# A change to a kernel

A Trainium2 kernel in raw Bass. Each change is traced through the code before it is run; then its result is given, and at the end why.

## The inputs

From the reference program:

~~~python
D_MODEL = 1024
BATCH = 1
SEQ = 256
DEPTH = 2
DEC_BATCH = 1
DEC_SEQ = 256
PAST_LEN = 128
GRID_W = 64
Q_BLOCK = 128
ROPE_THETA = 10000.0
EPS = 1e-6
N_HEADS_A = 8
N_KV_HEADS_A = 2
HEAD_DIM_A = 64
N_HEADS_B = 8
QK_NOPE_DIM = 64
QK_ROPE_DIM = 32
V_DIM_B = 64
Q_LORA = 256
KV_LORA = 128
WIDTH_A = N_HEADS_A * HEAD_DIM_A
WIDTH_B = N_HEADS_B * V_DIM_B
D_MIX = WIDTH_A + WIDTH_B
KV_WIDTH_A = N_KV_HEADS_A * HEAD_DIM_A
D_IN = WIDTH_A + 2 * KV_WIDTH_A + Q_LORA + KV_LORA + QK_ROPE_DIM
D_FF = 2816
CONV_W = 3
N_MOD = 6
kernel_name = "hybrid_gqa_mla_convffn_encoder"
_drawn_inputs = setup_inputs
def setup_inputs(seed: int = 0) -> dict:
    key = jax.random.key(seed)
    ks = jax.random.split(key, 24)
    f32 = jnp.float32
    def nrm(k, shape, scale):
        return jax.random.normal(k, shape, f32) * scale
    def gain(k, shape):
        return 1.0 + 0.02 * jax.random.normal(k, shape, f32)
    return {
        "x_prompt": nrm(ks[0], (BATCH, SEQ, D_MODEL), 1.0),
        "x_sample": nrm(ks[1], (DEC_BATCH, DEC_SEQ, D_MODEL), 1.0),
        "c_prompt": nrm(ks[2], (BATCH, D_MODEL), 1.0),
        "c_sample": nrm(ks[3], (DEC_BATCH, D_MODEL), 1.0),
        "w_ada": nrm(ks[4], (DEPTH, D_MODEL, N_MOD * D_MODEL), 0.02),
        "b_ada": nrm(ks[5], (DEPTH, N_MOD * D_MODEL), 0.01),
        "g_attn": gain(ks[6], (DEPTH, D_MODEL)),
        "w_in": nrm(ks[7], (DEPTH, D_MODEL, D_IN), D_MODEL ** -0.5),
        "g_q_a": gain(ks[8], (DEPTH, HEAD_DIM_A)),
        "g_k_a": gain(ks[9], (DEPTH, HEAD_DIM_A)),
        "g_cq": gain(ks[10], (DEPTH, Q_LORA)),
        "w_uq": nrm(ks[11], (DEPTH, Q_LORA, N_HEADS_B * (QK_NOPE_DIM + QK_ROPE_DIM)), Q_LORA ** -0.5),
        "g_ckv": gain(ks[12], (DEPTH, KV_LORA)),
        "w_ukv": nrm(ks[13], (DEPTH, KV_LORA, N_HEADS_B * (QK_NOPE_DIM + V_DIM_B)), KV_LORA ** -0.5),
        "g_out_a": gain(ks[14], (DEPTH, WIDTH_A)),
        "g_out_b": gain(ks[15], (DEPTH, WIDTH_B)),
        "w_o": nrm(ks[16], (DEPTH, D_MIX, D_MODEL), D_MIX ** -0.5),
        "g_ffn": gain(ks[17], (DEPTH, D_MODEL)),
        "w_up": nrm(ks[18], (DEPTH, D_MODEL, 2 * D_FF), D_MODEL ** -0.5),
        "conv_w": nrm(ks[19], (DEPTH, CONV_W, 2 * D_FF), CONV_W ** -0.5),
        "conv_b": nrm(ks[20], (DEPTH, 2 * D_FF), 0.01),
        "w_down": nrm(ks[21], (DEPTH, D_FF, D_MODEL), D_FF ** -0.5),
        "g_final": gain(ks[22], (D_MODEL,)),
    }
def setup_inputs(seed=0):
    import zlib
    import numpy as np
    out = dict(_drawn_inputs(seed))
    spreads = {}
    factors = {'g_attn': 8.0,
     'g_q_a': 8.0,
     'g_k_a': 8.0,
     'g_cq': 8.0,
     'g_ckv': 6.842,
     'g_out_a': 7.082,
     'g_out_b': 7.209,
     'g_ffn': 5.532,
     'conv_b': 8.0,
     'g_final': 2.821}
    for name, (base, spread) in spreads.items():
        noise = np.random.default_rng([zlib.crc32(name.encode()), seed]).standard_normal(out[name].shape)
        drawn = base * np.exp(spread * noise) if base else spread * noise
        out[name] = __import__('jax').numpy.asarray(drawn.astype(out[name].dtype))
    for name, factor in factors.items():
        out[name] = (out[name] * factor).astype(out[name].dtype)
    return out
~~~

## The kernel

This version passes the check below. Parts that the changes do not touch are left out, as marked.

~~~python
from contextlib import ExitStack
import concourse.bass as bass
import numpy as np
from concourse import mybir
F32 = mybir.dt.float32
F32R = mybir.dt.float32r
ALU = mybir.AluOpType
ACT = mybir.ActivationFunctionType
AX_X = mybir.AxisListType.X
P = 128
D_MODEL = 1024
DEPTH = 2
SEQ = 256
NSEQ = 2
T = NSEQ * SEQ
TT = T // P
KD = D_MODEL // P
GRID_W = 64
THETA = 10000.0
EPS = 1e-6
HEADS = 8
HD = 64
KV_HEADS = 2
NOPE = 64
ROT = 32
QK_B = NOPE + ROT
Q_LORA = 256
KV_LORA = 128
D_FF = 2816
FT = D_FF // P
N_MOD = 6
C_CQ = 0
C_CKV = C_CQ + Q_LORA
C_KR = C_CKV + KV_LORA
C_Q = C_KR + ROT
C_K = C_Q + HEADS * HD
C_V = C_K + KV_HEADS * HD
D_IN = C_V + KV_HEADS * HD
CHUNKS = [(C_Q, HEADS * HD, 2), (C_CQ, Q_LORA + KV_LORA + ROT, 2), (C_K, 2 * KV_HEADS * HD, 4)]
S_CHUNK = [0, KD // 2, KD]
LAT_BANK = (2, 3, 2)
SLOT = 1024
RING = 4
GROUPS = [8, 8, 6]
S_IN = 0
S_UQ = S_IN + 10
S_UKV = S_UQ + 2
S_WO = S_UKV + 1
S_FFN = S_WO + KD
SPARE = 2
S_SPARE = S_WO + RING
S_UP, S_DOWN = [], []
_at = S_FFN
for _n in GROUPS:
    S_UP.append(_at)
    S_DOWN.append(_at + 2 * _n)
    _at += 2 * _n + KD
SLOTS = _at
assert sum(GROUPS) == FT
PC_GATTN = 0
PC_GFFN = PC_GATTN + KD
PC_GOUT = PC_GFFN + KD
PC_GCQ = PC_GOUT + KD
PC_GCKV = PC_GCQ + 2
PC_BADA = PC_GCKV + 1
PC_CW = PC_BADA + N_MOD * KD
PC_CB = PC_CW + 3 * 2 * FT
NPC = PC_CB + 2 * FT
SHIFT_A, SCALE_A, GATE_A, SHIFT_F, SCALE_F, GATE_F = range(N_MOD)
PAIRS = [("a", s, (p, p + 4)) for s in range(NSEQ) for p in range(4)]
PAIRS += [("b", s, (h, h + 1)) for s in range(NSEQ) for h in range(0, HEADS, 2)]
NP = len(PAIRS)
NA = NP // 2
def pair_tile(j):
    group, _, heads = PAIRS[j]
    return heads[0] if group == "a" else KD // 2 + heads[0] // 2
UQ_NOPE = HEADS // 2
UQ_TILES = UQ_NOPE + HEADS // 4
QR_BLOCKS = [(c, x, u) for c in range(2) for x in range(2) for u in range(2)]
N_EVENTS = 3 * KD // 2
SUM_BANK = (6, 6, 4)
GROUP_TILES = (range(TT), range(TT // 2), range(TT // 2, TT))
GROUP_AT = (0, TT, TT)
S_BANK, PT_BANK, QT_BANK, O_BANK = (0, 2), 4, 6, 7
QK_BLOCKS = [(0, 0, 8), (1, 8, 2)]
ORDER = [(0, SCALE_A), (0, SCALE_F), (0, GATE_A), (0, SHIFT_F), (0, GATE_F),
         (1, SHIFT_A), (1, SCALE_A), (1, GATE_A), (1, SCALE_F), (1, SHIFT_F), (1, GATE_F)]
READY = [(0, SCALE_A), (0, GATE_A), (0, SHIFT_F), (0, SCALE_F)] + ORDER[4:]
# ... lines 89 to 95 stand in the diff
K_PE = 2 * KD - 1
def stream(n, j):
    if n in STREAMED:
        return K_PE + KD * STREAMED.index(n) + j
    i = DVE_SLOTS.index((n, j))
    return i if i < K_PE else i + N_PE
PC_FIRST = PC_BADA + 2 * KD
HALVED = (4, 5, 6, 7, 8, 10)
def ada_half(n, q):
    return (n + q // 4) % 2
TAIL = KD - 4
N_UPD = TAIL + 2 * (KD - TAIL)
def ada_plan():
    plan = [(("first", k), k // KD, 1) for k in range(KD - 3, KD)]
    plan += [(("in", 1), 6, 2), (("in", 2), S_UQ, 1), (("in", 3), S_UQ, 1)]
    plan += [(("stream", i), S_WO - 1, 1) for i in range(N_PE)]
    plan += [(("wo", 0), S_WO, 1)]
    ups = [[1] * 8, [1, 2, 1, 2, 1, 2, 1, 1], [2, 2, 1, 1, 1, 0]]
    downs = [[0, 1, 1, 1, 1, 1, 1, 2], [0, 1, 1, 1, 1, 1, 1, 2], [0] * 8]
    for g in range(len(GROUPS)):
        plan += [(("up", g, i), S_UP[g] + 2 * i, n) for i, n in enumerate(ups[g])]
        plan += [(("down", g, m), S_DOWN[g] + m, n) for m, n in enumerate(downs[g])]
    plan = [((0,) + key, at, n) for key, at, n in plan]
    plan += [((1, "in", n), SLOTS + at, takes) for n, at, takes in ((0, 4, 2), (1, 6, 2), (2, S_UQ, 1), (3, S_UQ, 1))]
    plan += [((1, "up", 0, i), SLOTS + S_UP[0] + 2 * i, 1) for i in range(GROUPS[0])]
    return plan
ADA_PLAN = ada_plan()
ADA_TAKES = {key: n for key, _, n in ADA_PLAN}
ADA_SLOT_AT = [0] * KD + [at for _, at, n in ADA_PLAN for _ in range(n)]
N_ADA = KD * len(ORDER)
assert len(ADA_SLOT_AT) == N_ADA, len(ADA_SLOT_AT)
AHEAD = 2 * RING
def behind(k):
    at = ADA_SLOT_AT[k - ADA_RING]
    if k < KD + ADA_RING:
        return (-1, -1, RING + 1, RING + 2)[k - KD]
    attention = at - at % SLOTS + S_WO - 1
    return min(at + AHEAD, attention + RING + 1) if at <= attention else at + AHEAD
ADA_BEHIND = [behind(k) for k in range(KD, N_ADA)]
ADA_BEHIND = [max(ADA_BEHIND[:k + 1]) for k in range(len(ADA_BEHIND))]
assert ADA_BEHIND[-1] < DEPTH * SLOTS
def plan_banks(L, count):
    use = {}
    def take(key, bank):
        use[key] = (bank, count[bank])
        count[bank] += 1
    for t in range(TT):
        take(("proj", 0, t), t)
    for t in range(TT):
        take(("proj", 1, t), 4 + t)
    for b in range(2):
        take(("kv", b), b)
    for j in range(3):
        take(("lat", j), LAT_BANK[j])
    for n in range(UQ_TILES):
        take(("uq", n), 4 + n % 4)
    take("kat", 3)
    take("krt", 1)
    for t in range(TT):
        take(("val", t), 2 + t)
    for p in range(HEADS // 2):
        take(("key", p), KEY_BANKS[p])
    for m in range(TAIL):
        take(("wo", m), m)
    for i in range(N_UPD - TAIL):
        take(("wo_half", i), HALF_BANKS[i % 3])
    for g, n in enumerate(GROUPS):
        for i in range(n):
            take(("up", g, i, 0), 2 * (i % 2))
            take(("up", g, i, 1), 2 * (i % 2) + 1)
        for m in range(KD if g < len(GROUPS) - 1 else TAIL):
            take(("down", g, m), DOWN_BANKS[m])
    for i in range(N_UPD - TAIL):
        take(("down_half", i), HALF_BANKS[i % 3])
    return use
HALF_BANKS = (4, 5, 2)
DOWN_BANKS = (4, 5, 0, 5, 4, 5, 4, 5)
KEY_BANKS = (7, 4, 5, 7)
USES = [0] * 8
USE = [plan_banks(L, USES) for L in range(DEPTH)]
def encoder_kernel(nc, x_t, c_t, c_wide, w_slots, first_slots, ada_slots, params, g_qk, g_fin, tables, q_table, ident_d, y_t):
    ctx = ExitStack()
    with ctx:
        base = [16512]
        def sem(name):
            return ctx.enter_context(nc.semaphore(name))
        def put(name, shape, dt=F32, at=None):
            size = 4 * int(np.prod(shape[1:]))
            if at is None:
                at = base[0]
                base[0] += (size + 31) // 32 * 32
            return nc.alloc_sbuf_tensor_at(name, shape, dt, offset=at)
        x = put("x", [P, KD, T])
        at_h = base[0]
        h_hi = put("h_hi", [P, KD, T], F32R)
        h_lo = put("h_lo", [P, KD, T], F32R)
        at_act = base[0]
        a_hi = put("a_hi", [P, 8, T], F32R)
        a_lo = put("a_lo", [P, 8, T], F32R)
        w_raw = put("w_raw", [P, RING, SLOT])
        w_hi = put("w_hi", [P, RING, SLOT], F32R)
        w_lo = put("w_lo", [P, RING, SLOT], F32R)
        ada_raw = put("ada_raw", [P, 4, SLOT])
        c_all = put("c_all", [P, NSEQ, SLOT])
        ada_prod = put("ada_prod", [P, SLOT])
        at_proj = base[0]
        proj = put("proj", [P, TT, D_IN])
        at_o = base[0]
        o_t = put("o_t", [P, KD, T])
        rstd = put("rstd", [P, TT])
        root = put("root", [P, TT])
        ssum = put("ssum", [P, T])
        mod = put("mod", [P, DEPTH, N_MOD, KD, NSEQ])
        cact = put("cact", [P, KD, NSEQ])
        par = put("par", [P, DEPTH, NPC])
        gqk = put("gqk", [P, DEPTH, 2, HD])
        gfin = put("gfin", [P, KD])
        tab = put("tab", [P, 2, 2 * (HD + ROT)])
        ident = put("ident", [P, P])
        ones = put("ones", [P, P])
        eps = put("eps", [P, 1])
        at_cg = base[0]
        cg_sg = put("cg_sg", [P, DEPTH, 2, 2, 2, HD])
        st_lat = put("st_lat", [P, 2, 8])
        st_qk = put("st_qk", [P, 2, 40])
        st_o = put("st_o", [P, 2, 8])
        va = put("va", [P, TT, KV_HEADS, HD])
        tq = put("tq", [P, 2, SEQ])
        sel_t = put("sel_t", [P, NSEQ])
        part = put("part", [P, 2, KD, NSEQ])
        unread = put("unread", [P, 6 * DEPTH + 1])
        assert base[0] <= nc.sbuf_usable_end, base[0]
        qn = put("qn", [P, HEADS // 2, T], at=at_h)
        qr = put("qr", [P, HEADS // 2, T], at=at_h + 8192)
        kr_t = put("kr_t", [P, T], at=at_h + 16384)
        nmx = put("nmx", [P, NP, 4], at=at_h + 18432)
        rsum = put("rsum", [P, NP, 4], at=at_h + 18688)
        rinv = put("rinv", [P, NP, 4], at=at_h + 18944)
        q_t4 = put("q_t4", [P, 4, SEQ], at=at_h + 20480)
        kn = put("kn", [P, HEADS // 2, T], at=at_h + 24576)
        ga_hi = put("ga_hi", [P, KD // 2, T], F32R, at=at_proj)
        ga_lo = put("ga_lo", [P, KD // 2, T], F32R, at=at_proj + 8192)
        vb = put("vb", [P, TT, HEADS, HD], at=at_act)
        at_att = at_act + 8192
        ct_hi = put("ct_hi", [P, 2, T], F32R, at=at_att)
        ct_lo = put("ct_lo", [P, 2, T], F32R, at=at_att + 4096)
        ct_kv = put("ct_kv", [P, TT, D_IN], F32R, at=at_proj)
        spare_hi = put("spare_hi", [P, SPARE, SLOT], F32R, at=at_att)
        spare_lo = put("spare_lo", [P, SPARE, SLOT], F32R, at=at_att + 8192)
        prob = put("prob", [P, 2, 4, SEQ], at=at_att)
        prob_t = put("prob_t", [P, 2, 2, 2, SEQ], at=at_att + 8192)
        q_t = put("q_t", [P, 2, SEQ], at=at_att + 16384)
        ka_t = put("ka_t", [P, T], at=at_att + 18432)
        ssq_b = put("ssq_b", [P, T], at=at_att + 18432)
        kr_pad = put("kr_pad", [P, TT, 4, ROT], at=at_att + 20480)
        kr_cos = put("kr_cos", [P, TT, ROT], at=at_att + 22528)
        kr_tmp = put("kr_tmp", [P, TT, ROT], at=at_att + 23040)
        o_sq = put("o_sq", [P, 2, SEQ], at=at_att + 22528)
        first_raw = put("first_raw", [P, KD, SLOT], at=at_act)
        xn = put("xn", [P, 4, T], at=at_o)
        first_prod = put("first_prod", [P, SLOT], at=at_o + 8192)
        sq_x = put("sq_x", [P, 2, T], at=at_o + 10240)
        junk = put("junk", [P, 512], at=at_o)
        sq0 = put("sq0", [P, KD, T], at=at_proj)
        sq_qk = put("sq_qk", [P, TT, HEADS * HD], at=at_o)
        rope_tmp = put("rope_tmp", [P, TT, HEADS * HD], at=at_o + 8192)
        q_rot = put("q_rot", [P, 2, 2, T], at=at_o + 8192)
        sq_k = proj[:, :, C_V:C_V + P]
        c_pad = ada_prod[:, 0:KD * 32].rearrange("p (k c) -> p k c", k=KD)
        sel = sel_t[:]
        scale_bias = part[:, 1].rearrange("p k s -> p (k s)")[:, 0:KD]
        def part_sb(h):
            at = KD * 32 + h % 3 * SEQ
            return ada_prod[:, at:at + SEQ]
        def stream_sums(a):
            return ps[:, O_BANK, SEQ + a * KD * NSEQ:SEQ + (a + 1) * KD * NSEQ]
        u_sb = put("u_sb", [P, 2, 2, T], at=at_proj)
        sil = put("sil", [P, 2, T], at=at_proj + 8192)
        af = put("af", [P, 2, T], at=at_proj + 12288)
        ps = ctx.enter_context(nc.psum_tensor("ps", [P, 8, 512], F32))
        def qk_stat(r, h0, nh):
            return st_qk[:, r, :].rearrange("p (t h) -> p t h", t=TT)[:, :, h0:h0 + nh]
        cos_a = tab[:, 0, 0:2 * HD].rearrange("p (e d) -> p e d", e=2)
        sin_a = tab[:, 1, 0:2 * HD].rearrange("p (e d) -> p e d", e=2)
        def latent(part, i):
            if i == 2:
                return ct_kv[:, :, part * P:part * P + P]
            return (ct_hi, ct_lo)[part][:, i, :].rearrange("p (t c) -> p t c", t=TT)
        def latent_bank(i):
            return ps[:, LAT_BANK[i], :].rearrange("p (t c) -> p t c", t=TT)
        def cg(L):
            return cg_sg[:, L, 0]
        def sg_t(L):
            return cg_sg[:, L, 1]
        cos_b = tab[:, 0, 2 * HD:].rearrange("p (e d) -> p e d", e=2)
        sin_b = tab[:, 1, 2 * HD:].rearrange("p (e d) -> p e d", e=2)
        c_landed = sem("c_landed")
        first_landed = [sem(f"first_landed{k}") for k in range(KD)]
        columns_full = sem("columns_full")
        columns_taken = sem("columns_taken")
        vector_full = sem("vector_full")
        vector_done = sem("vector_done")
        scale_bias_ready = sem("scale_bias_ready")
        par_first_landed = sem("par_first_landed")
        par_landed = sem("par_landed")
        x_landed = [sem(f"x_landed{q}") for q in range(KD // 2)]
        sq0_ready = sem("sq0_ready")
        sq0_summed = sem("sq0_summed")
        sums0_full = sem("sums0_full")
        c_exp_ready = sem("c_exp_ready")
        c_wide_landed = sem("c_wide_landed")
        ident_landed = sem("ident_landed")
        loaded = sem("loaded")
        tables_landed = sem("tables_landed")
        tables_ready = sem("tables_ready")
        raw_landed = [sem(f"raw_landed{j}") for j in range(RING)]
        raw_free = sem("raw_free")
        first_half_hi = sem("first_half_hi")
        first_half_done = sem("first_half_done")
        hi_done = sem("hi_done")
        split_done = sem("split_done")
        slot_free = sem("slot_free")
        ada_landed = [sem(f"ada_landed{j}") for j in range(4)]
        ada_used = sem("ada_used")
        ada_streamed = sem("ada_streamed")
        c_padded = sem("c_padded")
        part_taken = sem("part_taken")
        stream_full = sem("stream_full")
        mod_ready = sem("mod_ready")
        c_all_ready = sem("c_all_ready")
        full = [sem(f"bank_full{b}") for b in range(8)]
        free = [sem(f"bank_free{b}") for b in range(8)]
        const_ready = sem("const_ready")
        ssum_ready = sem("ssum_ready")
        sums_full = sem("sums_full")
# ... lines 331 to 384 left out
        def wait_full(eng, L, key, plus=0):
            eng.wait_ge(full[bank(key)], n_use(L, key) + 1 + plus)
        def wait_free(eng, L, key, plus=0):
# ... lines 388 to 390 left out
        def event(e):
            if e < KD // 2:
                return e, slice(0, T), ga_hi[:, e, :], ga_lo[:, e, :]
# ... lines 394 to 396 left out
        def sum_view(n):
            return ps[:, SUM_BANK[n], 0:T if n == 0 else SEQ]
# ... lines 399 to 566 left out
        def _(pe):
# ... lines 568 to 608 left out
            def out_part(L, m, ks, release=0):
# ... lines 610 to 613 left out
                for k in ks:
                    last_event = k if k < KD // 2 else k + KD // 2
                    pe.wait_ge(ot_ready, N_EVENTS * L + last_event + 1)
                    last = product(ps[:, bank(("wo", m)), :], [r[:, j, k * P:k * P + P] for r in (w_hi, w_lo)],
                                   out_operand(k, slice(0, T)), k == 0, k == KD - 1, release * int(k == ks[0]))
# ... lines 619 to 677 left out
            def x_sums(q):
                pe.wait_ge(sq0_summed, q + 1)
                for g in range(4):
                    last = mm(ps[32 * g:32 * g + 32, 6, 0:T], ones[:, 0:32], sq0[:, 2 * q, :], start=q == 0,
# ... lines 682 to 692 left out
            for L in range(DEPTH):
# ... lines 694 to 754 left out
                    if t % 2 == 1:
                        last.then_inc(full[t // 2], 1)
                    if t == 2:
                        pe.wait_ge(lat_ready, L + 1)
                        for i in range(2):
                            latent_transposes(L, i)
                def key_transposes():
                    wait_free(pe, L, "kat")
                    pe.wait_ge(qk_ready, len(QK_BLOCKS) * (L + 1))
                    for t in range(TT):
                        last = nc.tensor.transpose(ps[:, bank("kat"), t * P:t * P + P], proj[:, t, C_K:C_K + P], ident[:])
                    last.then_inc(full[bank("kat")], 1)
                    wait_free(pe, L, "krt")
                    pe.wait_ge(kr_ready, L + 1)
                    for t in range(TT):
                        last = nc.tensor.transpose(ps[:, bank("krt"), t * P:t * P + P],
                                                   kr_pad[:, t].rearrange("p r d -> p (r d)"), ident[:])
                    last.then_inc(full[bank("krt")], 1)
                def fill(j):
                    pe.wait_ge(qt_ready, NA * L + j)
                    if L == 0 and j >= 3:
                        pe.wait_ge(part_taken, j - 2)
                    if j == 0:
                        key = ("uq", QT_BANK - 4)
                        pe.wait_ge(free[QT_BANK], n_use(L, key) + 1)
                    for r in range(FILLS[L]):
                        _, s, heads = PAIRS[j + r]
                        for q in range(2):
                            last = nc.tensor.transpose(ps[:, QT_BANK, r * SEQ + q * P:r * SEQ + q * P + P],
                                                       proj[:, 2 * s + q, C_Q + heads[0] * P:C_Q + heads[0] * P + P], ident[:])
                    last.then_inc(qt_full, FILLS[L])
                pe.wait_ge(ct_ready, 3 * L + 2)
                for n in range(UQ_TILES):
                    j = slot(L, S_UQ + n // 4)
                    key = ("uq", n)
                    wait_free(pe, L, key)
                    for k in range(2):
                        at = (n % 4 * 2 + k) * P
                        last = product(ps[:, bank(key), :], [r[:, j, at:at + P] for r in (w_hi, w_lo)],
                                       [r[:, k, :] for r in (ct_hi, ct_lo)], k == 0, k == 1,
                                       {0: 2, 4: 1}.get(n, 0) * int(k == 0))
                    last.then_inc(full[bank(key)], 1)
                    if n == 3:
                        latent_transposes(L, 2)
                    if n == UQ_NOPE:
                        fill(0)
                    if n == UQ_TILES - 1:
                        key_transposes()
                def expand_values(t):
                    j = slot(L, S_UKV)
                    pe.wait_ge(ct_ready, 3 * L + 3)
                    key = ("val", t)
                    wait_free(pe, L, key)
                    product(ps[:, bank(key), :], [latent(r, 2)[:, t, :] for r in range(2)],
                            [r[:, j, 512:1024] for r in (w_hi, w_lo)], True, True,
                            int(t == 0)).then_inc(full[bank(key)], 1)
                def expand_keys(p):
                    j = (L * SLOTS + S_UKV) % RING
                    key = ("key", p)
                    wait_free(pe, L, key)
                    product(ps[:, bank(key), :].rearrange("p (t c) -> p t c", t=TT),
                            [r[:, j, p * P:p * P + P] for r in (w_hi, w_lo)], [latent(r, 2) for r in range(2)],
                            True, True).then_inc(full[bank(key)], 1)
                def scores(j):
                    group, s, heads = PAIRS[j]
                    c = slice(s * SEQ, (s + 1) * SEQ)
                    if group == "a":
                        pe.wait_ge(qt_ready, NA * L + j + 1)
                    if j == 0:
                        pe.wait_ge(ka_ready, L + 1)
                        for b, key in enumerate((("kv", 0), "krt")):
                            pe.wait_ge(free[b], n_use(L, key) + 1)
                    elif j == 1:
                        pe.wait_ge(ct_ready, 3 * L + 3)
                        for t in range(2):
                            pe.wait_ge(free[bank(("val", t))], n_use(L, ("val", t)) + 1)
                    else:
                        pe.wait_ge(exp_ready, 4 * (NP * L + j - 1))
                    if j == NA:
                        pe.wait_ge(krt_ready, L + 1)
                        pe.wait_ge(qr_landed, 16 * len(QR_BLOCKS) * (L + 1))
                    for q in range(2):
                        if group == "a":
                            queries = q_t[:, j % 2, :] if L == 0 else q_t4[:, j % 4, :]
                            parts = [(queries[:, q * P:q * P + P], ka_t[:, c])]
                        else:
                            p, at = heads[0] // 2, s * SEQ + q * P
                            parts = [(qn[:, p, at:at + P], kn[:, p, c]), (qr[:, p, at:at + P], kr_t[:, c])]
                        for n, (st, mv) in enumerate(parts):
                            for u in range(2):
                                r = slice(64 * u, 64 * u + 64)
                                last = mm(ps[:, S_BANK[j % 2] + u, q * SEQ:(q + 1) * SEQ], st[r], mv[r], start=n == 0,
                                          stop=n == len(parts) - 1)
                    last.then_inc(s_full, 1)
                def prob_transposes(j):
                    if j == 0:
                        for p in (1, 2):
                            pe.wait_ge(free[bank(("key", p))], n_use(L, ("key", p)) + 1)
                    pe.wait_ge(pt_ready, NP * L + j)
                    pe.wait_ge(rows_scaled, NP * L + j + 1)
                    for u in range(2):
                        for q in range(2):
                            for k in range(2):
                                last = nc.tensor.transpose(ps[:, PT_BANK + u, k * SEQ + q * P:k * SEQ + q * P + P],
                                                           prob[:, j % 2, 2 * u + q, k * P:k * P + P], ident[:])
                                if j == 0 and u + q + k == 0:
                                    last.then_inc(slot_free, 1)
                    last.then_inc(pt_full, 1)
                def outputs(j):
                    group, s, heads = PAIRS[j]
                    if j == 0:
                        pe.wait_ge(va_ready, 2 * L + 2)
                        pe.wait_ge(free[O_BANK], n_use(L, ("key", 3)) + 1)
                    pe.wait_ge(o_done, NP * L + j)
                    if L == 0 and j < 4 * len(STREAMED):
                        stream_select(j)
                    pe.wait_ge(pt_ready, NP * L + j + 1)
                    for k in range(2):
                        for u in range(2):
                            v = va[:, 2 * s + k, u, :] if group == "a" else vb[:, 2 * s + k, heads[u], :]
                            last = mm(ps[64 * u:64 * u + 64, O_BANK, 0:SEQ], v, prob_t[:, j % 2, u, k, :],
                                      start=(k == 0), stop=(k == 1))
                    last.then_inc(o_full, 1)
                def group_sums(n):
                    pe.wait_ge(o_summed, (NP - 1) * L + (NA, NA + 4, NP - 1)[n])
                    if n == 0:
                        pe.wait_ge(qt_ready, NA * (L + 1))
                        pe.wait_ge(part_taken, 4 * len(STREAMED))
                    elif n == 1:
                        pe.wait_ge(on_ready, N_EVENTS * L + KD // 2)
                    else:
                        pe.wait_ge(last_sq, L + 1)
                    total = ssum if n == 0 else ssq_b
                    for t in GROUP_TILES[n]:
                        at = ps[:, SUM_BANK[n], t:t + 1]
                        last = mm(at, total[:, t * P:t * P + P], ones[:, 0:1], start=True, stop=n < 2)
                        if n == 2:
                            last = mm(at, o_sq[:, 1, t % 2 * P:t % 2 * P + P], ones[:, 0:1], start=False, stop=True)
                    last.then_inc(group_sum, 1)
                def group_spread(n):
                    pe.wait_ge(group_root, 3 * L + n + 1)
                    for t in GROUP_TILES[n]:
                        at = (t - GROUP_TILES[n][0]) * P
                        last = mm(ps[:, SUM_BANK[n], at:at + P], st_o[:, 0, GROUP_AT[n] + t:GROUP_AT[n] + t + 1].broadcast_to([P, P]),
                                  ident[:], start=True, stop=True)
                    last.then_inc(group_full, 1)
                def stream_products(h):
                    if h == 0:
                        pe.wait_ge(c_padded, 2)
                    if h + 2 < NA:
                        pe.wait_ge(qt_ready, h + 3)
                    pe.wait_ge(part_taken, h)
                    for r in range(2):
                        k = K_PE + 2 * h + r
                        pe.wait_ge(ada_landed[k % 4], 16 * (k // 4 + 1))
                        for g in range(4):
                            last = mm(ps[32 * g:32 * g + 32, QT_BANK, 0:SEQ], c_pad[:, 4 * r + g, :],
                                      ada_raw[:, k % 4, g * SEQ:(g + 1) * SEQ], start=r == 0, stop=r == 1)
                        last.then_inc(ada_streamed, 1)
                def stream_select(h):
                    pe.wait_ge(part_taken, h + 1)
                    for f in range(2):
                        at = h % 4 * 2 * NSEQ + f * NSEQ
                        last = mm(stream_sums(h // 4)[:, at:at + NSEQ], part_sb(h)[:, f * P:f * P + P], sel, start=True,
                                  stop=True)
                    last.then_inc(stream_full, 1)
                expand_values(0)
                expand_values(1)
                for i in range(NP + 3):
                    if i < NP:
                        scores(i)
                    if i + 1 < NA and (i + 1) % FILLS[L] == 0:
# ... lines 927 to 1015 left out
        def _(act):
# ... lines 1017 to 1035 left out
            def square(n, e):
# ... lines 1037 to 1039 left out
                m, c = e, slice(0, T)
# ... lines 1041 to 1132 left out
            sums = ps[:, 6, 0:T]
# ... lines 1134 to 1164 left out
            for L in range(DEPTH):
# ... lines 1166 to 1244 left out
                for i in range(NP + 2):
# ... lines 1246 to 1256 left out
                    if L == 0 and 0 <= i - 1 < 4 * len(STREAMED):
# ... lines 1258 to 1260 left out
                        nc.scalar.copy(part_sb(i - 1), ps[:, QT_BANK, 0:SEQ]).then_inc(part_taken, 1)
# ... lines 1262 to 1324 left out
        def _(dve):
# ... lines 1326 to 1474 left out
            def add_square(n, e):
                dve.wait_ge(sq_ready, N_UPD * (n - 1) + e + 1)
                c = slice(0, T)
# ... lines 1478 to 1553 left out
            for L in range(DEPTH):
# ... lines 1555 to 1573 left out
                            dve.wait_ge(qk_sq, 6 * L + t + 1)
                        elif t % 2 == 0:
                            dve.wait_ge(va_ready, 2 * L + t // 2 + 1)
                        for f in range(2):
                            tb = sg_t(L)[:, w, t % 2:t % 2 + 1, :].rearrange("p o (s f d) -> p o s f d", s=2, f=2)[:, :, :, f, :]
                            V.tensor_tensor(view(rope_tmp[:, t, 0:nh * HD], f), view(head_tile(b, t), 1 - f),
                                            tb.broadcast_to([P, nh, 2, HD // 4]), ALU.mult)
                    V.drain()
                    for t in range(TT):
                        xv = head_tile(b, t).rearrange("p (h d) -> p h d", d=HD)
                        V.tensor_tensor(xv, xv, cg(L)[:, w, t % 2:t % 2 + 1, :].broadcast_to([P, nh, HD]), ALU.mult)
                    V.tensor_reduce(out=qk_stat(0, h0, nh),
                                    in_=(sq_qk[:] if b == 0 else sq_k).rearrange("p t (h d) -> p t h d", d=HD),
                                    op=ALU.add, axis=AX_X)
                    V.drain()
                    dve.sem_inc(qk_ms, 1)
                    for t in range(TT):
                        V.tensor_tensor(head_tile(b, t), head_tile(b, t), rope_tmp[:, t, 0:nh * HD], ALU.add)
                def scale_heads(b):
                    w, h0, nh = QK_BLOCKS[b]
                    dve.wait_ge(qk_root, len(QK_BLOCKS) * L + b + 1)
                    V.reciprocal(qk_stat(0, h0, nh), qk_stat(1, h0, nh))
                    V.drain()
                    for t in range(TT):
                        V.tensor_tensor(proj[:, t, C_Q + h0 * HD:C_Q + (h0 + nh) * HD].rearrange("p (h d) -> p h d", d=HD),
                                        head_tile(b, t).rearrange("p (h d) -> p h d", d=HD),
                                        st_qk[:, 0, :].rearrange("p (t h o) -> p t h o", t=TT, o=1)[:, t, h0:h0 + nh, :]
                                        .broadcast_to([P, nh, HD]), ALU.mult)
                    V.drain()
                    dve.sem_inc(qk_ready, 1)
                V.drain()
                ada_at(L, ("in", 0))
                rotate(0)
                scale_heads(0)
                for t in range(TT):
                    dve.sem_inc(free[t], 1)
                ada_at(L, ("in", 1))
                dve.wait_ge(lat_sq, L + 1)
                V.reciprocal(st_lat[:, 0, :], st_lat[:, 1, :])
                V.drain()
                for t in range(TT):
                    V.tensor_scalar(proj[:, t, C_CQ:C_CKV], ps[:, 4 + t, C_CQ:C_CKV], st_lat[:, 0, t:t + 1], None, ALU.mult)
                    V.tensor_scalar(proj[:, t, C_CKV:C_KR], ps[:, 4 + t, C_CKV:C_KR], st_lat[:, 0, 4 + t:5 + t], None,
                                    ALU.mult)
                V.drain()
                dve.sem_inc(lat_ready, 1)
                kr = ps[:, 4:4 + TT, C_KR:C_KR + ROT]
                for e in range(2):
                    for f in range(2):
                        V.tensor_tensor(rot_view(kr_tmp[:, e::2, :], f), rot_view(kr[:, e::2, :], 1 - f),
                                        rot_view(sin_b[:, e:e + 1, :], f).broadcast_to([P, 2, ROT // 2]), ALU.mult)
                for e in range(2):
                    V.tensor_tensor(kr_cos[:, e::2, :], kr[:, e::2, :], cos_b[:, e:e + 1, :].broadcast_to([P, 2, ROT]),
                                    ALU.mult)
                V.drain()
                for t in range(TT):
                    dve.sem_inc(free[4 + t], 1)
                def twice(ap):
                    return ap.rearrange("p t (o d) -> p t o d", o=1).broadcast_to([P, TT, 2, ap.shape[-1]])
                V.tensor_tensor(kr_pad[:, :, 0::2, :], twice(kr_cos[:]), twice(kr_tmp[:]), ALU.add)
                for f in range(2):
                    V.tensor_tensor(kr_pad[:, :, 1::2, f * ROT // 2:(f + 1) * ROT // 2], twice(rot_view(kr_cos[:], 1 - f)),
                                    twice(rot_view(kr_tmp[:], 1 - f)), ALU.add)
                V.drain()
                dve.sem_inc(kr_ready, 1)
                ada_at(L, ("in", 2))
                for i in range(2):
                    latent_lo(i)
                rotate(1)
                scale_heads(1)
                for b in range(2):
                    dve.sem_inc(free[b], 1)
                ada_at(L, ("in", 3))
                latent_lo(2)
                if L == 0:
                    dve.wait_ge(q_table_landed, 16)
                def halves(ap):
                    return ap.rearrange("p (s t) -> p s t", s=NSEQ)
                def take_fill(j):
                    n = FILLS[L]
                    dve.wait_ge(qt_full, NA * L + j + n)
                    if j >= 2 * n:
                        dve.wait_ge(s_full, NP * L + j - n)
                    if L == 0:
                        V.tensor_copy(q_t[:, j % 2, :], ps[:, QT_BANK, 0:SEQ])
                    else:
                        V.tensor_copy(q_t4[:, j % 4:j % 4 + 2, :].rearrange("p r c -> p (r c)"), ps[:, QT_BANK, 0:T])
                    V.drain()
                    dve.sem_inc(qt_ready, n)
                take_fill(0)
                for a in range(HEADS // 4):
                    key = ("uq", UQ_NOPE + a)
                    wait_full(dve, L, key)
                    for c in range(2):
                        V.tensor_tensor(halves(q_rot[:, c, a, :]), halves(ps[:, bank(key), :]),
                                        tq[:, c:c + 1, :].broadcast_to([P, NSEQ, SEQ]), ALU.mult)
                    V.drain()
                    dve.sem_inc(free[bank(key)], 1)
                    dve.sem_inc(q_rot_ready, 1)
                def pad_c():
                    V.memset(c_pad, 0.0)
                    V.drain()
                    V.tensor_copy(c_pad[:, :, 0:NSEQ], cact[:])
                    V.drain()
                    dve.sem_inc(c_padded, 1)
                def take_stream(a):
                    dve.wait_ge(stream_full, 4 * (a + 1))
                    L, v = ORDER[STREAMED[a]]
                    finish(L, v, stream_sums(a).rearrange("p (k s) -> p k s", s=NSEQ))
                def maxima(j):
                    b = S_BANK[j % 2]
                    dve.wait_ge(s_full, NP * L + j + 1)
                    V.tensor_reduce(out=nmx[:, j, :], in_=ps[:, b:b + 2, :].rearrange("p u (q k) -> p (u q) k", q=2),
                                    op=ALU.max, axis=AX_X, negate=True).then_inc(max_ready, 1)
                def take_values(t):
                    key = ("val", t)
                    wait_full(dve, L, key)
                    V.tensor_copy(vb[:, t].rearrange("p h d -> p (h d)"), ps[:, bank(key), :])
                    V.drain()
                    dve.sem_inc(free[bank(key)], 1)
                def take_keys(p):
                    key = ("key", p)
                    wait_full(dve, L, key)
                    V.tensor_copy(kn[:, p, :], ps[:, bank(key), :])
                    V.drain()
                    dve.sem_inc(free[bank(key)], 1)
                def scale_rows(j):
                    dve.wait_ge(exp_ready, 4 * (NP * L + j + 1))
                    V.reciprocal(rinv[:, j, :], rsum[:, j, :])
                    V.drain()
                    V.tensor_tensor(prob[:, j % 2], prob[:, j % 2],
                                    rinv[:, j, :].rearrange("p (c o) -> p c o", o=1).broadcast_to([P, 4, SEQ]),
                                    ALU.mult).then_inc(rows_scaled, 1)
                def take_outputs(j):
                    _, s, _ = PAIRS[j]
                    k, c = pair_tile(j), slice(s * SEQ, (s + 1) * SEQ)
                    o = ps[:, O_BANK, 0:SEQ]
                    dve.wait_ge(o_full, NP * L + j + 1)
                    V.tensor_copy(o_t[:, k, c], o)
                    V.drain()
                    if L == 0 and j in STREAM_ENDS:
                        take_stream(STREAM_ENDS.index(j))
                    dve.sem_inc(o_done, 1)
                    if j == NP - 1:
                        V.tensor_tensor(o_sq[:, 1, :], o_t[:, k, c], o_t[:, k, c], ALU.mult).then_inc(last_sq, 1)
                for i in range(NP + 1):
                    if i < NP:
                        maxima(i)
                    if i + 1 < NA and (i + 1) % FILLS[L] == 0:
                        take_fill(i + 1)
                    if i == 0:
                        take_values(3)
                        take_keys(0)
                    if i == 1:
                        take_keys(1)
                    if i >= 1:
                        scale_rows(i - 1)
                    if i == 2:
                        take_keys(3)
                    if i >= 3 and (L == 0 or i - 3 >= NA):
                        take_outputs(i - 3)
                    if L == 0 and i in (0,):
                        pad_c()
                    if NA + 4 <= i < NP:
                        output_scaled(L, i - NA - 4)
                    if i == NP - 2:
                        output_lo(L, 0)
                    if i == NP - 1:
                        output_lo(L, 1)
                    if i == NP:
# ... lines 1744 to 1819 left out
def _pack(inp):
    f = {k: np.asarray(v) for k, v in inp.items()}
    xs = np.concatenate([f["x_prompt"].reshape(SEQ, D_MODEL), f["x_sample"].reshape(SEQ, D_MODEL)], 0)
    x_t = xs.T.reshape(KD, P, T).transpose(1, 0, 2)
# ... lines 1824 to 1855 left out
        at = S_IN + S_CHUNK[c]
# ... lines 1857 to 1889 left out
def kernel(**inputs):
# ... lines 1891 to 1895 left out
    y = nc.dram_tensor("y_t", (P, KD, T), F32, kind="ExternalOutput").ap()
# ... lines 1897 to 1900 left out
~~~

## The check

Each version is built for the chip and then run in the instruction-level simulator with its race detector on. The run must end, and the outputs must be finite and agree with the reference within bounds. A version can fail by a data race, a semaphore race, a deadlock, NaN or inf, wrong values, a read of memory that it has not written, or a refusal by the build. The simulator fills memory that was never written with NaN and refuses most reads of bytes that still belong to an earlier tile. The race detector takes semaphore waits and drains, with what follows from them, as order. Queue order serves between TensorE's matmuls and transposes, except in the row-tile case below; on another engine it does not order a compute instruction's write after an earlier compute instruction's read, whatever the distance. It also counts as data races, when nothing orders them, two engines on one PSUM bank and 32-partition quadrant, reads included; two matmuls from different row tiles of one tiling mode into one bank and quadrant; and two Pool instructions in which different Q7 cores both read or both write the same 16 partitions, the cores being counted from each operand's start partition. A wait on an engine's compute instruction covers its earlier compute instructions. Most reads of SBUF or PSUM bytes last written under another tensor's name are refused, padding included.

## Change 1, to the kernel above

~~~diff
--- before.py
+++ after.py
@@ -89,7 +89,7 @@
 ADA_NUMBER = {v: n for n, v in enumerate(READY)}
 ADA_RING = 4
 STREAMED = (2, 3)
-FILLS = (1, 2)
+FILLS = (2, 2)
 N_PE = KD * len(STREAMED)
 STREAM_ENDS = [4 * a + 3 for a in range(len(STREAMED))]
 DVE_SLOTS = [(n, j) for n in range(len(ORDER)) if n not in STREAMED for j in range(KD)]
~~~

### Trace

1. The diff has one hunk. `FILLS = (1, 2)` becomes `(2, 2)`, so `FILLS[0]` goes from 1 to 2. It is used in `fill` (trip count of `r`, increment of `qt_full`), in `take_fill` (`n`, increment of `qt_ready`), and in the two guards `(i + 1) % FILLS[L] == 0`. It touches bank 6 (`QT_BANK`), `proj`, `q_t`, `qt_full` and `qt_ready`, in layer 0 only.

2. PE side, first trip. At `n == UQ_NOPE` (4), `fill(0)` waits `qt_ready` >= 0 and `free[QT_BANK]`. With `for r in range(FILLS[L])` it now transposes pairs 0 and 1, into columns 0:256 and 256:512. That is 512 fp32, one 2 KiB bank as the Trainium skill's PSUM page gives it, so the output stays in bounds. `last.then_inc(qt_full, FILLS[L])` gives 2. Does the second half read `proj` columns that are not ready? Pair 1 is also s = 0 and differs only in `heads[0]`. `scale_heads(0)` scales all eight query heads in one block before `qk_ready` is raised, so pair 1 is as ready as pair 0. This closes.

3. DVE side, first trip. `take_fill(0)` has n = 2 and waits `qt_full` >= 2, which step 2 meets. `j >= 2 * n` is 0 >= 4, false. The copy is chosen by `if L == 0:` and not by n: `V.tensor_copy(q_t[:, j % 2, :], ps[:, QT_BANK, 0:SEQ])`. It moves columns 0:256 into `q_t[:, 0]`. Columns 256:512 are not copied. After the drain, `dve.sem_inc(qt_ready, n)` raises `qt_ready` to 2, announcing two pairs.

4. Does a later trip write `q_t[:, 1]`? The guard `i + 1 < NA and (i + 1) % 2 == 0`, with NA = 8, calls `take_fill` at i = 1, 3, 5 for j = 2, 4, 6. With j = 0 that makes every j even, so `j % 2` is 0 each time. In layer 1 the copy goes to `q_t4`. The printed code has no other write to `q_t`, so slot 1 is never written under that name.

5. Who reads slot 1? `scores(j)` in group "a", layer 0, uses `q_t[:, j % 2, :]`. `scores(0)` needs `qt_ready` >= 1 and reads slot 0, which is valid. `scores(1)` waits `qt_ready` >= 2, already met, then `ct_ready` and the frees of the two value banks, then reads `q_t[:, 1, 0:128]`. Nothing wrote those bytes as `q_t`.

6. What do those bytes hold? `q_t` starts at `at_att + 16384`, which is `at_act + 24576`; slot 1 begins 1024 bytes later, at `at_act + 25600`. `first_raw` covers `at_act` to `at_act + 32768` and `a_lo` covers `at_act + 16384` to `at_act + 32768`, so the range lies inside both. `first_raw` is the landing place of the first modulation slots, so slot 1 most likely holds its bytes. If nothing had landed there the bytes would be unwritten. Either way the read is refused before a wrong score can form.

7. Can a hang come before `scores(1)`? `stream_products(0)` waits `qt_ready` >= 3, which now arrives only with `take_fill(2)`, fed by `fill(2)`. The later call site of `fill` and that of `stream_products` lie in the left-out lines 927 to 1015. In the passing version `qt_ready` 3 also needed `fill(2)`, and the printed guard reaches that at i = 1, after `scores(1)`. A call placed before it would have hung there too. So no stream wait stands in front of `scores(1)`. On DVE, skipping `take_fill(1)` at i = 0 leaves `maxima(0)`, `take_values(3)` and `take_keys(0)`, none of which needs it. No hang comes first.

8. Is there an earlier race on bank 6 or `q_t`? Between `fill(0)` and `scores(1)`, uq tile 5 uses bank 5, the key transposes use 3 and 1, `expand_values` uses 2 to 5, `scores(0)` uses 0 and 1, and `expand_keys(0)` uses 7; none is bank 6. DVE's read of bank 6 follows `qt_full`. The rewrite of `q_t[:, 0]` in `take_fill(2)` skips its own `s_full` wait, since 2 >= 4 is false. `maxima(1)` runs just before it on DVE and waits `s_full` >= 2, so `scores(0)` has finished. That closes, and it lies later anyway.

9. Weighing: one certain fault on every schedule. `scores(1)` in layer 0 reads `q_t[:, 1]`, which the one-pair copy in `take_fill` no longer fills, while `qt_ready` claims it is there. The bytes belong to another tensor's name or were never written. Wrong values would follow only if the read were allowed. The forecast is a refused read at the second pair's scores.

Verdict before the run: it reads memory that it has not written, or goes out of bounds (chance of passing: 2 in 100).

### Result

The version read memory that it had not written, or went out of bounds.

~~~text
RuntimeError: Attempt to read data for sbuf tensor q_t_101 (id: 58) accessed memory that's potentially conflicting with
  - first_raw_108 (line 187, 
~~~

## Trying a fix

Steps 3 to 5 found this fault: `q_t_101` is `q_t`, and `first_raw_108` is the tensor whose bytes step 6 places under slot 1. The message is cut after `line 187,`. A repair can fill both slots of `q_t` in `take_fill` before `qt_ready` rises by 2.

~~~diff
--- before.py
+++ after.py
@@ -1656,5 +1656,5 @@
                         dve.wait_ge(s_full, NP * L + j - n)
                     if L == 0:
-                        V.tensor_copy(q_t[:, j % 2, :], ps[:, QT_BANK, 0:SEQ])
+                        V.tensor_copy(q_t[:, 0:2, :].rearrange("p r c -> p (r c)"), ps[:, QT_BANK, 0:T])
                     else:
                         V.tensor_copy(q_t4[:, j % 4:j % 4 + 2, :].rearrange("p r c -> p (r c)"), ps[:, QT_BANK, 0:T])
~~~

Both slots are written and drained before `qt_ready` rises. Rewriting them needs scores up to j - 1 finished; `maxima(i)` waits `s_full` >= i + 1 = j just before. Fills 4 and 6 wait `part_taken` >= 2 and 4, covering the stream products that likely precede them in bank 6. The copy holds 512 elements on each side. The remaining risk is the hidden order of `fill` and `stream_products` calls, which looks small. Chance of passing: 90 in 100.

The patched version passed the check.

The run bears out the cause: with both slots filled, the check passes (not run on a chip). The patch cures the fault, adds no wait and keeps the change whole. The forecast rests on an assumed order of the later `fill` and `stream_products` calls, which lie in left-out lines. One place could be mended: `if j >= 2 * n:` and the `s_full` wait under it allow for four slots, while `q_t` has two. The wait in `maxima` covers the rewrite.

## Why change 1 failed

The deciding rule is the check's: most reads of bytes last written under another tensor's name are refused. In the passing kernel `FILLS[0]` is 1, so `take_fill(1)` runs at i = 0 and fills slot 1 before `qt_ready` reaches 2. By the code a chip would be harmed too, since in layer 0 the scores of group "a"'s odd pairs would use stale bytes as queries (not run).

The trace in hindsight. Steps 3 to 5 decided it: the copy chosen by layer, the even j, and the read of slot 1. One detail needs mending. Step 6's "Either way the read is refused" goes further than the check states, since never-written memory is filled with NaN and the stated refusal is for bytes of another tensor; the check counts a read of unwritten memory as a failure all the same. Step 7's list for DVE at i = 0 leaves out `pad_c()`, which does not need `take_fill(1)` either.

The result speaks to step 6's open doubt: the tensor named as potentially conflicting is the one that step 6 thought most likely, so the bytes were most likely its own and not unwritten. Step 7 leaned on left-out call sites of `fill` and `stream_products`, and supported its point by the passing version's need for `fill(2)`; the refused read agrees that no hang came first. Step 8's argument that `maxima(1)` orders the rewrite of `q_t[:, 0]` carries over to the patched version, where `take_fill(2)` rewrites both slots: `s_full` >= 2 also covers `scores(1)`.

To carry over. When a batch count held per layer is changed, check that every copy branch and buffer index still chosen by the layer moves as many items as the semaphore increment announces.
